# A change to a kernel

A Trainium2 kernel in Tile. Each change is traced through the code before it is run; then its result is given, and at the end why.

## The inputs

From the reference program:

~~~python
D_MODEL = 1024
BATCH = 1
SEQ = 1024
DEPTH = 2
A_HEADS = 4
A_KEY_DIM = 128
A_VAL_DIM = 128
A_KEY_WIDTH = A_HEADS * A_KEY_DIM
A_WIDTH = A_HEADS * A_VAL_DIM
HGRN_CHUNK = 64
B_WIDTH = D_MODEL - A_WIDTH
B_BLOCKS = 8
B_BLOCK_DIM = B_WIDTH // B_BLOCKS
B_CONV = 4
RG_C = 8.0
C_HEADS = 16
C_HEAD_DIM = D_MODEL // C_HEADS
Q_BLOCK = 128
D_FF = 2816
FFN_CONV = 3
EPS = 1e-6
N_EVEN = (DEPTH + 1) // 2
N_ODD = DEPTH // 2
EVEN_SIZES = (A_KEY_WIDTH, A_KEY_WIDTH, A_WIDTH, A_WIDTH, B_WIDTH, B_WIDTH)
EVEN_IN = sum(EVEN_SIZES)
ODD_SIZES = (D_MODEL, D_MODEL, D_MODEL, C_HEADS)
ODD_IN = sum(ODD_SIZES)
kernel_name = 'hybrid_hgrn2_rglru_fox_convffn'
_drawn_inputs = setup_inputs
def setup_inputs(seed: int = 0) -> dict:
    key = jax.random.key(seed)
    ks = jax.random.split(key, 20)
    f32 = jnp.float32
    nrm = jax.random.normal
    a0 = jax.random.uniform(ks[11], (N_EVEN, B_WIDTH), f32, 0.9 ** (1.0 / RG_C), 0.999 ** (1.0 / RG_C))
    return {
        'x': nrm(ks[0], (BATCH, SEQ, D_MODEL), f32),
        'norm_gains': 1.0 + 0.1 * nrm(ks[1], (DEPTH, 4, D_MODEL), f32),
        'even_w_in': nrm(ks[2], (N_EVEN, D_MODEL, EVEN_IN), f32) * D_MODEL ** -0.5,
        'hgrn_lb_logits': 0.1 * nrm(ks[3], (DEPTH + 1, A_KEY_WIDTH), f32),
        'hgrn_norm': 1.0 + 0.1 * nrm(ks[4], (N_EVEN, A_WIDTH), f32),
        'rg_conv_w': nrm(ks[5], (N_EVEN, B_CONV, B_WIDTH), f32) * B_CONV ** -0.5,
        'rg_conv_b': 0.01 * nrm(ks[6], (N_EVEN, B_WIDTH), f32),
        'rg_wa': nrm(ks[7], (N_EVEN, B_BLOCKS, B_BLOCK_DIM, B_BLOCK_DIM), f32) * B_BLOCK_DIM ** -0.5,
        'rg_ba': 0.01 * nrm(ks[8], (N_EVEN, B_WIDTH), f32),
        'rg_wx': nrm(ks[9], (N_EVEN, B_BLOCKS, B_BLOCK_DIM, B_BLOCK_DIM), f32) * B_BLOCK_DIM ** -0.5,
        'rg_bx': 0.01 * nrm(ks[10], (N_EVEN, B_WIDTH), f32),
        'rg_lambda': jnp.log(a0) - jnp.log1p(-a0),
        'even_w_out': nrm(ks[12], (N_EVEN, A_WIDTH + B_WIDTH, D_MODEL), f32) * (A_WIDTH + B_WIDTH) ** -0.5,
        'odd_w_in': nrm(ks[13], (N_ODD, D_MODEL, ODD_IN), f32) * D_MODEL ** -0.5,
        'fox_f_bias': jax.random.uniform(ks[14], (N_ODD, C_HEADS), f32, 1.0, 5.0),
        'odd_w_out': nrm(ks[15], (N_ODD, D_MODEL, D_MODEL), f32) * D_MODEL ** -0.5,
        'ffn_w_up': nrm(ks[16], (DEPTH, D_MODEL, 2 * D_FF), f32) * D_MODEL ** -0.5,
        'ffn_conv_w': nrm(ks[17], (DEPTH, FFN_CONV, 2 * D_FF), f32) * FFN_CONV ** -0.5,
        'ffn_conv_b': 0.01 * nrm(ks[18], (DEPTH, 2 * D_FF), f32),
        'ffn_w_down': nrm(ks[19], (DEPTH, D_FF, D_MODEL), f32) * D_FF ** -0.5,
    }
def setup_inputs(seed=0):
    import zlib
    import numpy as np
    out = dict(_drawn_inputs(seed))
    spreads = {}
    factors = {'hgrn_lb_logits': 8.0, 'rg_ba': 34.946, 'rg_bx': 25.755, 'ffn_conv_b': 4.76}
    for name, (base, spread) in spreads.items():
        noise = np.random.default_rng([zlib.crc32(name.encode()), seed]).standard_normal(out[name].shape)
        drawn = base * np.exp(spread * noise) if base else spread * noise
        out[name] = __import__('jax').numpy.asarray(drawn.astype(out[name].dtype))
    for name, factor in factors.items():
        out[name] = (out[name] * factor).astype(out[name].dtype)
    return out
~~~

## The kernel

This version passes the check below. Parts that the changes do not touch are left out, as marked.

~~~python
from contextlib import ExitStack
import concourse.bass as bass
import concourse.tile as tile
from concourse import mybir
from concourse.masks import make_identity
from concourse._compat import with_exitstack
F32 = mybir.dt.float32
F32R = mybir.dt.float32r
I32 = mybir.dt.int32
BF16 = mybir.dt.bfloat16
U8 = mybir.dt.uint8
AF = mybir.ActivationFunctionType
ALU = mybir.AluOpType
AX = mybir.AxisListType
PSUM = bass.MemoryType.PSUM
DRAM = bass.MemoryType.DRAM
P = 128
D = 1024
T = 1024
KT = D // P
HT = 512
NH = T // HT
DFF = 2816
FT = DFF // P
EPS = 1e-6
NEG = -3.0e38
NSLOT = 23
NHALF = 11
PASSES = ((0, 1), (2,), (3,))
@with_exitstack
def hybrid_kernel(
    ctx: ExitStack,
    tc: tile.TileContext,
    x: bass.AP,
    norm_gains: bass.AP,
# ... lines 36 to 54 left out
):
    nc = tc.nc
    act, dve, pe, pool = nc.scalar, nc.vector, nc.tensor, nc.gpsimd
    const = ctx.enter_context(tc.tile_pool(name="const", bufs=1))
    dram = ctx.enter_context(tc.tile_pool(name="dram", bufs=1, space=DRAM))
    hpool = ctx.enter_context(tc.tile_pool(name="hpool", bufs=4))
    spool = ctx.enter_context(tc.tile_pool(name="spool", bufs=NSLOT))
    mpool = ctx.enter_context(tc.tile_pool(name="mpool", bufs=NHALF))
    rawp = ctx.enter_context(tc.tile_pool(name="rawp", bufs=3))
    wp = ctx.enter_context(tc.tile_pool(name="wp", bufs=4))
    small = ctx.enter_context(tc.tile_pool(name="small", bufs=3))
    psp = ctx.enter_context(tc.tile_pool(name="psp", bufs=2, space=PSUM))
    low = [False]
    def slot(name, shape=(P, D), dt=F32):
        return spool.tile(list(shape), dt, tag="s4", name=name)
    def half_slot(name, shape=(P, HT), dt=F32):
        return mpool.tile(list(shape), dt, tag="s2", name=name)
    def bank(name):
        return psp.tile([P, HT], F32, tag="b4", name=name, bufs=4)
    def pj():
        return psp.tile([P, HT], F32, tag="pj", name="pj")
    def tr():
        return psp.tile([P, 4, P], F32, tag="tr", name="tr")
    def scoped(name, bufs, space=None):
        kw = {} if space is None else {"space": space}
        return tc.tile_pool(name=name, bufs=bufs, reuse_waits="tile", **kw)
    x_rows = [x[0, t * P : (t + 1) * P, :] for t in range(8)]
    out_rows = [out[0, t * P : (t + 1) * P, :] for t in range(8)]
    mids = [
        [dram.tile([P, D], F32, tag=f"mid{i}_{t}", name=f"mid{i}_{t}") for t in range(8)]
        for i in range(3)
    ]
    ident = const.tile([P, P], F32, name="ident")
    make_identity(nc, ident)
    def rsqrt(v, n, tagp):
        y = small.tile([P, n], F32, tag=f"ry{n}", name=f"ry_{tagp}")
        c = small.tile([P, n], F32, tag=f"rc{n}", name=f"rc_{tagp}")
        dve.tensor_scalar(
            out=y.bitcast(I32), in0=v.bitcast(I32), scalar1=-0.5, scalar2=float(0x5F3759DF),
            op0=ALU.mult, op1=ALU.add,
        )
        for _ in range(3):
            dve.tensor_tensor(out=c, in0=y, in1=y, op=ALU.mult)
            dve.scalar_tensor_tensor(out=c, in0=c, scalar=-0.5, in1=v, op0=ALU.mult, op1=ALU.mult)
            dve.scalar_tensor_tensor(out=y, in0=c, scalar=1.5, in1=y, op0=ALU.add, op1=ALU.mult)
        return y
    def log1p_into(o, e, tmp, tmp2):
        dve.tensor_scalar(out=tmp, in0=e, scalar1=2.0, scalar2=None, op0=ALU.add)
        dve.reciprocal(out=tmp, in_=tmp)
        dve.tensor_tensor(out=tmp, in0=tmp, in1=e, op=ALU.mult)
        dve.tensor_tensor(out=tmp2, in0=tmp, in1=tmp, op=ALU.mult)
        dve.tensor_scalar(out=o, in0=tmp2, scalar1=1.0 / 15.0, scalar2=None, op0=ALU.mult)
        for n in (13, 11, 9, 7, 5, 3):
            dve.scalar_tensor_tensor(out=o, in0=o, scalar=1.0 / n, in1=tmp2, op0=ALU.add, op1=ALU.mult)
        dve.scalar_tensor_tensor(out=o, in0=o, scalar=1.0, in1=tmp, op0=ALU.add, op1=ALU.mult)
    def load_split(src, a, alloc=None):
        b = HT // a
        raw = rawp.tile([P, a, b], F32, tag="raw", name="raw")
        nc.sync.dma_start(out=raw, in_=src)
        if alloc is None:
            hl = wp.tile([P, 2, a, b], F32R, tag="hl", name="hl")
        else:
            hl = alloc([P, 2, a, b])
        act.copy(hl[:, 0], raw)
        (pool if low[0] else dve).tensor_tensor(out=hl[:, 1], in0=raw, in1=hl[:, 0].bitcast(F32), op=ALU.subtract)
        return hl
    def split(hi, lo, src):
        act.copy(hi, src)
        dve.tensor_tensor(out=lo, in0=src, in1=hi.bitcast(F32), op=ALU.subtract)
    def mm3(o, wh, wl, xh, xl, start, stop):
        pe.matmul(o, wh, xh, start=start, stop=False)
        pe.matmul(o, wh, xl, start=False, stop=False)
        pe.matmul(o, wl, xh, start=False, stop=stop)
    def load_cols(w, c0, alloc=None):
        wr = w[:, c0 : c0 + P].rearrange("(k p) c -> p k c", p=P)
        return [load_split(wr[:, 4 * i : 4 * i + 4, :], 4, alloc) for i in range(2)]
    def proj_steps(o, wt, h, half):
        hh, hl = h[half]
        for k in range(KT):
            w = wt[k // 4]
            mm3(o, w[:, 0, k % 4], w[:, 1, k % 4], hh[:, k, :], hl[:, k, :], k == 0, k == KT - 1)
            yield
    def proj_cols(o, wt, h, half):
        for _ in proj_steps(o, wt, h, half):
            pass
    def new_h():
        return [
            tuple(hpool.tile([P, KT, HT], F32R, tag="hT", name=f"h{s}{i}") for s in "hl")
            for i in range(NH)
        ]
    def gain_bcast(l, i):
        gs = []
        for n in range(2):
            g = half_slot(f"gain{l}{i}")
            nc.gpsimd.dma_start(out=g, in_=norm_gains[l, i, n * HT : (n + 1) * HT].partition_broadcast(P))
            gs.append(g)
        return gs
    def moments(n, parts):
        ss = small.tile([P, n], F32, tag=f"m{n}", name="ss")
        srcs = parts if isinstance(parts, list) else [parts]
        if len(srcs) == 2:
            dve.tensor_tensor(out=ss, in0=srcs[0], in1=srcs[1], op=ALU.add)
            dve.tensor_scalar(out=ss, in0=ss, scalar1=1.0 / D, scalar2=EPS, op0=ALU.mult, op1=ALU.add)
        else:
            dve.tensor_scalar(out=ss, in0=srcs[0], scalar1=1.0 / D, scalar2=EPS, op0=ALU.mult, op1=ALU.add)
        return rsqrt(ss, n, "m")
    def norm_rows(xts, g, inplace=False):
        n = len(xts)
        ss = small.tile([P, n], F32, tag=f"ss{n}", name="ss")
# ... lines 164 to 177 left out
    def turn_rows(ts, hts, h):
        for t, ht in zip(ts, hts):
            hh, hl = h[t // 4]
            c0 = (t % 4) * P
            for q in range(2):
                tp = tr()
                for k in range(4):
                    pe.transpose(tp[:, k, :], ht[:, (4 * q + k) * P : (4 * q + k + 1) * P], ident)
                split(hh[:, 4 * q : 4 * q + 4, c0 : c0 + P], hl[:, 4 * q : 4 * q + 4, c0 : c0 + P], tp)
    def pre_norm(ts, xts, g, h):
        turn_rows(ts, norm_rows(xts, g), h)
    def tok_proj(half, tiles, wsrc, xsrc, gpost, dst, tail, early, passes=((0, 1, 2, 3),), beside=None, part=None, kept={}):
        nk = len(tiles)
        ss0 = small.tile([P, 4], F32, tag="ss0", name="ss0")
        ss1 = small.tile([P, 4], F32, tag="ss1", name="ss1")
        def product(nh, acc, ks):
            for k in ks:
                w = kept[k] if nh and k in kept else load_split(wsrc(k, nh), 1)
                if beside and nh == 0:
                    beside(k)
                at = tiles[k]
                for tt, o in acc.items():
                    ah = at[:, 0, tt * P : (tt + 1) * P]
                    al = at[:, 1, tt * P : (tt + 1) * P]
                    mm3(o, ah, al, w[:, 0, 0], w[:, 1, 0], k == ks[0], k == ks[-1])
# ... lines 203 to 209 left out
        def squares(tts):
            for tt in tts:
                y1[tt] = slot("y1")
                if part:
                    dve.tensor_tensor(out=y1[tt][:, :HT], in0=acc[tt], in1=part[tt], op=ALU.add)
                    acc[tt] = y1[tt][:, :HT]
                act.activation(out=y1[tt][:, HT:], in_=acc[tt], func=AF.Square, accum_out=ss1[:, tt : tt + 1])
        def gains(tts):
            for tt in tts:
                dve.tensor_tensor(out=y1[tt][:, HT:], in0=acc[tt], in1=gpost[1], op=ALU.mult)
        for ps in passes:
# ... lines 221 to 229 left out
            for n in range(0, len(ps), 2):
                tts = ps[n : n + 2]
                xts = []
                if not early:
                    squares(tts)
                cols = slice(tts[0], tts[-1] + 1)
                rs = moments(len(tts), [ss0[:, cols], ss1[:, cols]])
                if not early:
                    gains(tts)
                for i, tt in enumerate(tts):
                    xt = slot("xt")
                    nc.sync.dma_start(out=xt, in_=xsrc[4 * half + tt])
                    y, r = y1[tt], rs[:, i : i + 1]
                    for cs, src in ((slice(0, HT), y0[tt]), (slice(HT, D), y[:, HT:])):
                        dve.scalar_tensor_tensor(
                            out=y[:, cs], in0=src, scalar=r, in1=xt[:, cs], op0=ALU.mult, op1=ALU.add
                        )
                    if len(tts) == 1:
                        nc.scalar.dma_start(out=dst[4 * half + tt][:, :HT], in_=y[:, :HT])
                        nc.sync.dma_start(out=dst[4 * half + tt][:, HT:], in_=y[:, HT:])
                    else:
                        nc.sync.dma_start(out=dst[4 * half + tt], in_=y)
                    xts.append(y)
                tail([4 * half + tt for tt in tts], xts)
    def tail_to(hn, g):
        return lambda ts, xts: pre_norm(ts, xts, g, hn)
    def ffn(l, h, xsrc, dst, tail):
        gpost = gain_bcast(l, 3)
        cw = cws[l]
        for half in range(NH):
            acts = []
            for f in range(FT):
                low[0] = f < 4
                conv = []
                for s in range(2):
                    c = s * FT + f
                    wt = load_cols(ffn_w_up[l], c * P)
                    u = pj()
                    proj_cols(u, wt, h, half)
                    y = half_slot("cv")
                    act.activation(
                        out=y, in_=u, func=AF.Identity, scale=cw[:, 2, c : c + 1], bias=cw[:, 3, c : c + 1]
                    )
                    for d in (1, 2):
# ... lines 274 to 278 left out
                        if half:
# ... lines 280 to 282 left out
                            )
                    if not half:
                        dve.tensor_copy(halo[:, c, :], u[:, HT - 2 :])
                    conv.append(y)
                gt, vl = conv
                act.activation(out=gt, in_=gt, func=AF.Gelu_apprx_tanh)
                dve.tensor_tensor(out=gt, in0=gt, in1=vl, op=ALU.mult)
                a = slot("act", (P, 2, HT), F32R)
                split(a[:, 0], a[:, 1], gt)
                acts.append(a)
            wsrc = lambda k, nh: ffn_w_down[l, k * P : (k + 1) * P, nh * HT : (nh + 1) * HT].unsqueeze(1)
            if l == 0 or half == 0:
                tok_proj(half, acts, wsrc, xsrc, gpost, dst, tail, True)
                continue
            room = [hpool.tile([P, 4, 2, 1, HT], F32R, tag="hT", name="wk") for _ in range(4)]
            kept = {}
            def keep(k):
                if k < 16:
                    kept[k] = load_split(wsrc(k, 1), 1, lambda shape: room[k // 4][:, k % 4])
            tok_proj(half, acts, wsrc, xsrc, gpost, dst, tail, False, passes=PASSES, beside=keep, kept=kept)
    lb1 = const.tile([P, 4], F32, name="lb1")
    lbm = const.tile([P, 4], F32, name="lbm")
    vec = const.tile([P, 48], F32, name="vec")
    sp8 = const.tile([P, 4], F32, name="sp8")
    sp8n = const.tile([P, 4], F32, name="sp8n")
    cws = [const.tile([P, 4, 2 * FT], F32, name=f"cw{l}") for l in range(2)]
    fb = const.tile([16, 1], F32, name="fb")
    halo = const.tile([P, 2 * FT, 2], F32, name="halo")
    rh = const.tile([P, 4, 3], F32, name="rh")
    mask = const.tile([P, 4, P], U8, name="mask")
    rst = const.tile([P, HT], BF16, name="rst")
    cmask = const.tile([P, P], U8, name="cmask")
    negs = const.tile([P, P], F32, name="negs")
    bdw = [const.tile([P, P], F32, name=f"bd{n}") for n in range(2)]
    hg = vec[:, 12:16]
    cvw = vec[:, 16:32].rearrange("p (r h) -> p r h", r=4)
    cvb = vec[:, 32:36]
    rba = vec[:, 36:40]
    rbx = vec[:, 40:44]
    later = []
    def after(n, fn):
        later.append([n, fn])
    def run_later(force=False):
        for it in later:
            it[0] -= 1
        while later:
            due = [it for it in later if force or it[0] <= 0]
            if not due:
                break
            for it in due:
                later.remove(it)
                it[1]()
    def mixer_vectors():
        vt = half_slot("vt", (P, P))
        pool.memset(vt, 0.0)
        srcs = [
# ... lines 339 to 350 left out
        tv = tr()[:, 0, :]
        pe.transpose(tv, vt, ident)
        dve.tensor_copy(vec, tv[:, :48])
        lbv = vec[:, 0:12].rearrange("p (r h) -> p r h", r=3)
        mx = small.tile([P, 4], F32, tag="mx", name="mx", bufs=1)
        dve.tensor_tensor(out=mx, in0=lbv[:, 0], in1=lbv[:, 1], op=ALU.max)
        dve.tensor_tensor(out=mx, in0=mx, in1=lbv[:, 2], op=ALU.max)
        ex = small.tile([P, 3, 4], F32, tag="ex", name="ex", bufs=1)
        for i in range(3):
            dve.tensor_tensor(out=ex[:, i], in0=lbv[:, i], in1=mx, op=ALU.subtract)
        act.activation(out=ex, in_=ex, func=AF.Exp)
        dve.tensor_tensor(out=mx, in0=ex[:, 0], in1=ex[:, 1], op=ALU.add)
        dve.tensor_tensor(out=mx, in0=mx, in1=ex[:, 2], op=ALU.add)
        dve.reciprocal(out=mx, in_=mx)
        dve.tensor_tensor(out=lb1, in0=ex[:, 0], in1=mx, op=ALU.mult)
        dve.tensor_scalar(out=lbm, in0=lb1, scalar1=-1.0, scalar2=1.0, op0=ALU.mult, op1=ALU.add)
    def decay_vectors():
        lam = vec[:, 44:48]
        e = small.tile([P, 4], F32, tag="se", name="se", bufs=1)
        a1 = small.tile([P, 4], F32, tag="sa", name="sa", bufs=1)
        a2 = small.tile([P, 4], F32, tag="sb", name="sb", bufs=1)
        dve.scalar_tensor_tensor(out=e, in0=lam, scalar=-1.0, in1=lam, op0=ALU.mult, op1=ALU.min)
        act.activation(out=e, in_=e, func=AF.Exp)
        log1p_into(sp8, e, a1, a2)
        dve.tensor_scalar(out=a1, in0=lam, scalar1=-1.0, scalar2=0.0, op0=ALU.mult, op1=ALU.max)
        dve.scalar_tensor_tensor(out=sp8, in0=sp8, scalar=2.0, in1=a1, op0=ALU.mult, op1=ALU.add)
        dve.tensor_scalar(out=sp8, in0=sp8, scalar1=8.0, scalar2=None, op0=ALU.mult)
        dve.tensor_scalar(out=sp8n, in0=sp8, scalar1=-1.0, scalar2=None, op0=ALU.mult)
    def conv_vectors():
        for l in range(2):
            for j in range(2):
                ct = half_slot("ct", (P, P))
                pool.memset(ct, 0.0)
                for i in range(2):
                    tap = 2 * j + i
                    s = ffn_conv_w[l, tap] if tap < 3 else ffn_conv_b[l]
                    nc.gpsimd.dma_start(
                        out=ct[i * 2 * FT : (i + 1) * 2 * FT, :], in_=s.rearrange("(f p) -> f p", p=P)
                    )
                def turn(l=l, j=j, ct=ct):
                    tv = tr()[:, 0, :]
                    pe.transpose(tv, ct, ident)
                    dve.tensor_copy(
                        cws[l][:, 2 * j : 2 * j + 2, :], tv[:, : 4 * FT].rearrange("p (i f) -> p i f", i=2)
                    )
                after(16 + 4 * l + 2 * j, turn)
        nc.gpsimd.dma_start(out=fb, in_=fox_f_bias.rearrange("o c -> c o"))
    w_in = even_w_in[0]
    mix = [[None] * NH for _ in range(8)]
    h = new_h()
    scz = [half_slot("scz", (P, 4, P)) for _ in range(NH)]
    for w in bdw:
        pool.memset(w, 0.0)
    def masks():
        mtmp = half_slot("mtmp", (P, 2, 64))
        pool.memset(mtmp, 1.0)
        pool.affine_select(
# ... lines 408 to 413 left out
        )
        for i in range(4):
            dve.tensor_copy(mask[:, i, :], mtmp.rearrange("p a b -> p (a b)"))
        for z in scz:
            pool.memset(z, 0.0)
    def hgrn_blocks(hd):
        fgs, k1s, kts, qs_, vs_, sgs_ = (slot(n, (P, NH, HT)) for n in ("fg", "k1", "kt", "q", "v", "sg"))
        lb_c, lbm_c = lb1[:, hd : hd + 1], lbm[:, hd : hd + 1]
        kts, vs_ = (t.rearrange("p h (a b) -> p h a b", b=P) for t in (kts, vs_))
        prev = [None]
        def forget(half, o):
            fg, k1 = fgs[:, half], k1s[:, half]
            kh = half_slot("s")
            act.activation(out=fg, in_=o, func=AF.Sigmoid)
            dve.tensor_scalar(out=fg, in0=fg, scalar1=lbm_c, scalar2=lb_c, op0=ALU.mult, op1=ALU.add)
            dve.tensor_scalar(out=kh, in0=fg, scalar1=-1.0, scalar2=1.0, op0=ALU.mult, op1=ALU.add)
            act.activation(out=fg, in_=fg, func=AF.Ln)
            b = half_slot("s")
            dve.tensor_tensor_scan(b, rst, fg, 0.0, ALU.mult, ALU.add)
            act.activation(out=fg, in_=b, func=AF.Exp)
            act.activation(out=k1, in_=b, func=AF.Exp, scale=-1.0)
            dve.tensor_tensor(out=k1, in0=k1, in1=kh, op=ALU.mult)
            b3 = b.rearrange("p (n c) -> p n c", c=64)
            dve.tensor_tensor(out=b3, in0=b3[:, :, 63:64].to_broadcast([P, 8, 64]), in1=b3, op=ALU.subtract)
            act.activation(out=b, in_=b, func=AF.Exp)
            dve.tensor_tensor(out=kh, in0=kh, in1=b, op=ALU.mult)
            def turn():
                kT = tr()
                for i in range(4):
                    pe.transpose(kT[:, i, :], kh[:, i * P : (i + 1) * P], ident)
                act.copy(kts[:, half], kT)
            after(26, turn)
        def query(half, o):
            q = qs_[:, half]
            act.activation(out=q, in_=o, func=AF.Sigmoid)
            dve.tensor_tensor(out=q, in0=o, in1=q, op=ALU.mult)
            dve.tensor_tensor(out=q, in0=q, in1=fgs[:, half], op=ALU.mult)
        def value(half, o):
            vT = half_slot("s")
            act.copy(vT, o)
            def turn():
                t = tr()
                for i in range(4):
                    pe.transpose(t[:, i, :], vT[:, i * P : (i + 1) * P], ident)
                act.copy(vs_[:, half], t)
            after(4, turn)
        def gate(half, o):
            act.activation(out=sgs_[:, half], in_=o, func=AF.Sigmoid)
            after(4, lambda: scores(half))
        def scores(half):
            fg, k1, q, kt, v = fgs[:, half], k1s[:, half], qs_[:, half], kts[:, half], vs_[:, half]
            st = tr()
            for i in range(4):
                cs = slice(i * P, (i + 1) * P)
                pe.matmul(st[:, i, :], k1[:, cs], q[:, cs], start=True, stop=True)
            sc = scz[half]
            dve.copy_predicated(sc, mask, st)
            ups = [bank("u").rearrange("p (a b) -> p a b", b=P) for _ in range(2)]
            for n in range(8):
                r0 = 64 * (n % 2)
                pe.matmul(
                    ups[n % 2][:, n // 2, :], kt[r0 : r0 + 64, n // 2, :], v[r0 : r0 + 64, n // 2, :],
                    start=True, stop=True,
                )
            states = []
            for n in range(8):
                states.append(prev[0])
                if n % 4 == 0:
                    sg4 = half_slot("S", (P, 4, P))
                s = sg4[:, n % 4, :]
                u = ups[n % 2][:, n // 2, :]
                if prev[0] is None:
                    dve.tensor_copy(s, u)
                else:
                    dve.scalar_tensor_tensor(
                        out=s, in0=prev[0], scalar=fg[:, 64 * n + 63 : 64 * n + 64], in1=u,
                        op0=ALU.mult, op1=ALU.add,
                    )
                prev[0] = s
            after(8, lambda: combine(half, states))
        def combine(half, states):
            q, v, sg, sc = qs_[:, half], vs_[:, half], sgs_[:, half], scz[half]
            om = bank("om").rearrange("p (a b) -> p a b", b=P)
            for i in range(4):
                pe.matmul(om[:, i, :], sc[:, i, :], v[:, i, :], start=True, stop=False, skip_group_check=True)
                for e2 in range(2):
                    s = states[2 * i + e2]
                    if s is None:
                        continue
                    c0 = i * P + 64 * e2
                    pe.matmul(
                        om[64 * e2 : 64 * e2 + 64, i, :], q[:, c0 : c0 + 64], s,
                        start=False, stop=(e2 == 1), skip_group_check=True,
                    )
            on = half_slot("on", (P, 4, P))
            act.activation(out=on, in_=om, func=AF.Square)
            ss = small.tile([P, 4], F32, tag="ss4", name="ss4")
            dve.tensor_reduce(out=ss, in_=on, axis=AX.X, op=ALU.add)
            dve.tensor_scalar(out=ss, in0=ss, scalar1=1.0 / P, scalar2=EPS, op0=ALU.mult, op1=ALU.add)
            rs = rsqrt(ss, 4, "hg")
            dve.tensor_tensor(out=on, in0=om, in1=rs.unsqueeze(2).to_broadcast([P, 4, P]), op=ALU.mult)
            def finish():
                oT = tr()
                for i in range(4):
                    pe.transpose(oT[:, i, :], on[:, i, :], ident)
                dve.scalar_tensor_tensor(
                    out=sg, in0=oT.rearrange("p a b -> p (a b)"), scalar=hg[:, hd : hd + 1], in1=sg,
                    op0=ALU.mult, op1=ALU.mult,
                )
                m = mix[hd][half] = slot("mix", (P, 2, HT), F32R)
                split(m[:, 0], m[:, 1], sg)
            after(10, finish)
        return [(512, forget), (0, query), (1024, value), (1536, gate)]
    hs = {}
    def rg_x(c):
        cc = slice(c, c + 1)
        for w, src in zip(bdw, (rg_wa, rg_wx)):
            for i in range(2):
                nc.gpsimd.dma_start(out=w[64 * i : 64 * i + 64, 64 * i : 64 * i + 64], in_=src[0, 2 * c + i])
        xfs, gas, gxs, hhs = (slot(n, (P, NH, HT)) for n in ("xf", "ga", "gx", "hs"))
        def conv(half, o):
            xf = xfs[:, half]
            act.activation(out=xf, in_=o, func=AF.Identity, scale=cvw[:, 3, cc], bias=cvb[:, cc])
            for d in (1, 2, 3):
                wcol = cvw[:, 3 - d, cc]
                dve.scalar_tensor_tensor(
                    out=xf[:, d:], in0=o[:, : HT - d], scalar=wcol, in1=xf[:, d:], op0=ALU.mult, op1=ALU.add
                )
                if half:
                    dve.scalar_tensor_tensor(
                        out=xf[:, :d], in0=rh[:, c, 3 - d :], scalar=wcol, in1=xf[:, :d],
                        op0=ALU.mult, op1=ALU.add,
                    )
            if not half:
                dve.tensor_copy(rh[:, c, :], o[:, HT - 3 :])
            after(14, lambda: gates(half))
        def gates(half):
            xf = xfs[:, half]
            ra, ix = gas[:, half], gxs[:, half]
            for gt, w, bias in ((ra, bdw[0], rba), (ix, bdw[1], rbx)):
                gp = bank("gp")
                pe.matmul(gp, w, xf, start=True, stop=True)
                act.activation(out=gt, in_=gp, func=AF.Sigmoid, bias=bias[:, cc])
            dve.tensor_tensor(out=ix, in0=ix, in1=xf, op=ALU.mult)
            a = xf
            act.activation(out=a, in_=ra, func=AF.Exp, scale=sp8n[:, cc])
            act.activation(out=ra, in_=ra, func=AF.Tanh, scale=sp8[:, cc])
            w = half_slot("s")
            dve.tensor_tensor(out=w, in0=a, in1=a, op=ALU.mult)
            dve.scalar_tensor_tensor(out=w, in0=w, scalar=1.0, in1=ra, op0=ALU.add, op1=ALU.mult)
            act.activation(out=w, in_=w, func=AF.Sqrt)
            dve.tensor_tensor(out=w, in0=w, in1=ix, op=ALU.mult)
            hh = hhs[:, half]
            dve.tensor_tensor_scan(hh, a, w, hhs[:, 0, HT - 1 : HT] if half else 0.0, ALU.mult, ALU.add)
            hs[c, half] = hh
        return [(2048, conv)]
    def rg_y(c):
        def gelu(half, o):
            gy = half_slot("s")
            act.activation(out=gy, in_=o, func=AF.Gelu_apprx_tanh)
            dve.tensor_tensor(out=gy, in0=gy, in1=hs.pop((c, half)), op=ALU.mult)
            m = mix[4 + c][half] = slot("mix", (P, 2, HT), F32R)
            split(m[:, 0], m[:, 1], gy)
        return [(2560, gelu)]
    def block(evac, halves, wt):
        for half in halves:
            o = pj()
            for _ in proj_steps(o, wt, h, half):
                run_later()
            evac(half, o)
    g = gain_bcast(0, 0)
    pool.memset(rst, 1.0)
    pool.memset(rst.rearrange("p (n c) -> p n c", c=64)[:, :, 0:1], 0.0)
    xts = []
    for t in range(8):
        xt = slot("xt")
        nc.sync.dma_start(out=xt, in_=x_rows[t])
        xts.append(xt)
    order = [(hgrn_blocks, 1), (hgrn_blocks, 2), (hgrn_blocks, 3)]
    order += [(fn, c) for c in range(4) for fn in (rg_x, rg_y)]
    with tc.manual_schedule(engines={nc.tensor.engine}):
        ts = lambda n: range(2 * n, 2 * n + 2)
        rows = lambda n: norm_rows(xts[2 * n : 2 * n + 2], g, True)
        for n in range(2):
            turn_rows(ts(n), rows(n), h)
        rest = [rows(n) for n in (2, 3)]
        mixer_vectors()
        blocks = hgrn_blocks(0)
        low[0] = True
        ws = [load_cols(w_in, col, None if n < 2 else lambda s: slot("w0", s, F32R)) for n, (col, _) in enumerate(blocks)]
        low[0] = False
        masks()
        for half in range(NH):
            for n, (col, evac) in enumerate(blocks):
                block(evac, [half], ws[n])
                if half == 0 and n in (2, 3):
                    turn_rows(ts(n), rest[n - 2], h)
        for fn, i in order:
            if fn is hgrn_blocks and i == 1:
                conv_vectors()
                decay_vectors()
            for col, evac in fn(i):
                block(evac, range(NH), load_cols(w_in, col + i * P))
        run_later(True)
    h2 = new_h()
    gpost = gain_bcast(0, 1)
    tail = tail_to(h2, gain_bcast(0, 2))
    for half in range(NH):
        tok_proj(
            half, [mix[k][half] for k in range(8)],
            lambda k, nh: even_w_out[0, k * P : (k + 1) * P, nh * HT : (nh + 1) * HT].unsqueeze(1),
            x_rows, gpost, mids[0], tail, half == 0,
        )
    h3 = new_h()
    w_in1 = odd_w_in[0]
    od = [[dram.tile([P, HT], F32, tag=f"od{j}_{i}", name=f"od{j}_{i}") for i in range(NH)] for j in range(8)]
    qa = dram.tile([16, 4, T], F32, tag="qa", name="qa")
    ka = dram.tile([16, 4, T], F32, tag="ka", name="ka")
    zd = dram.tile([16, T], F32, tag="zd", name="zd")
    gs = {}
    def gate_setup():
        segs = slot("segs", (P, 8, P))
        gs["seg"] = [segs[:, i, :] for i in range(8)]
        gs["crs"] = slot("crs", (P, 5, P), F32R)
        ones, pfx = gs["seg"][5], gs["seg"][6]
        prefix = pfx.rearrange("p (a b) -> p a b", b=8)
        wf = gs["wf"] = slot("wf", (P, KT, P), F32R)
        wr = rawp.tile([P, KT, 16], F32, tag="raw", name="wfr")
        nc.sync.dma_start(out=wr, in_=w_in1[:, 3072:3088].rearrange("(k p) c -> p k c", p=P))
        pool.memset(wf.bitcast(F32), 0.0)
        split(wf[:, :, 0:16], wf[:, :, 32:48], wr)
        pool.memset(ones, 1.0)
        pool.memset(prefix, 1.0)
# ... lines 647 to 655 left out
        pool.tensor_copy(onr, ones)
        for dst, r0 in ((qa, 0), (ka, 2)):
            for i in range(2):
                nc.sync.dma_start(out=dst[:, r0 + i, :].rearrange("h (s c) -> h s c", c=P), in_=onr.bitcast(F32))
    def gate_logits(half):
        wf = gs["wf"]
        o = pj()
        hh, hl = h3[half]
        for k in range(KT):
            pe.matmul(o, wf[:, k, :], hh[:, k, :], start=(k == 0), stop=False)
            pe.matmul(o, wf[:, k, :], hl[:, k, :], start=False, stop=(k == KT - 1))
        zt = half_slot("zt", (16, HT))
        act.copy(zt, o[32:48, :])
        dve.scalar_tensor_tensor(out=zt, in0=o[0:16, :], scalar=fb, in1=zt, op0=ALU.add, op1=ALU.add)
        nc.sync.dma_start(out=zd[:, half * HT : (half + 1) * HT], in_=zt)
    def gate_sums():
        z, e, s1, s2, ls, ones = gs["seg"][:6]
        nc.sync.dma_start(out=z, in_=zd.rearrange("h (s c) -> (h s) c", c=P))
        dve.scalar_tensor_tensor(out=e, in0=z, scalar=-1.0, in1=z, op0=ALU.mult, op1=ALU.min)
        act.activation(out=e, in_=e, func=AF.Exp)
        log1p_into(ls, e, s1, s2)
        dve.tensor_scalar(out=z, in0=z, scalar1=0.0, scalar2=None, op0=ALU.min)
        dve.scalar_tensor_tensor(out=ls, in0=ls, scalar=-2.0, in1=z, op0=ALU.mult, op1=ALU.add)
        dve.tensor_tensor_scan(s1, ones, ls, 0.0, ALU.mult, ALU.add)
    def gate_rows():
        s1, pfx, c, crs = gs["seg"][2], gs["seg"][6], gs["seg"][7], gs["crs"]
        off = pj()
        pe.matmul(off[:, 0:2], pfx, s1[:, P - 2 : P], start=True, stop=True)
        offs = small.tile([P, 1], F32, tag="offs", name="offs", bufs=1)
        dve.tensor_copy(offs, off[:, 1:2])
        for n, (sign, dst, r0) in enumerate(((1.0, qa, 2), (-1.0, ka, 0))):
# ... lines 687 to 699 left out
    bufs = {}
    def qkv_slots(par, nm):
        if (par, nm) not in bufs:
            if nm == "v":
                bufs[par, nm] = [slot("v", (P, 8, P), F32R) for _ in range(2)]
            else:
                bufs[par, nm] = [[slot(f"{nm}{n}", (P, T), F32R) for _ in range(2)] for n in range(2)]
        return bufs[par, nm]
    MINE = [slice(0, 64), slice(64, 128)]
    def evac_q(j, half, o):
        cs = slice(half * HT, (half + 1) * HT)
        q1, q2 = proj[j]["q"]
        for i in range(2):
            mine, oth = MINE[i], MINE[1 - i]
            act.mul(q1[i][mine, cs], o[mine, :], 0.125)
            nc.sync.dma_start(out=q1[i][oth, cs].bitcast(F32), in_=q1[i][mine, cs].bitcast(F32))
            dve.scalar_tensor_tensor(
                out=q2[i][0:64, cs], in0=o[mine, :], scalar=0.125,
                in1=q1[i][mine, cs].bitcast(F32), op0=ALU.mult, op1=ALU.subtract,
            )
    def evac_k(j, half, o):
        cs = slice(half * HT, (half + 1) * HT)
        k1, k2 = proj[j]["k"]
        for i in range(2):
            mine, oth = MINE[i], MINE[1 - i]
            act.copy(k1[i][mine, cs], o[mine, :])
            nc.sync.dma_start(out=k2[i][0:64, cs].bitcast(F32), in_=k1[i][mine, cs].bitcast(F32))
            dve.tensor_tensor(
                out=k1[i][oth, cs], in0=o[mine, :], in1=k1[i][mine, cs].bitcast(F32), op=ALU.subtract
            )
    def evac_v(j, half, o):
        vT = half_slot("vT")
        act.copy(vT, o)
        vs = proj[j]["v"]
        def finish():
            t = tr() if j == 7 else pj().rearrange("p (a b) -> p a b", b=P)
            for i in range(4):
                pe.transpose(t[:, i, :], vT[:, i * P : (i + 1) * P], ident)
            kb = slice(4 * half, 4 * half + 4)
            for i in range(2):
                mine, oth = MINE[i], MINE[1 - i]
                split(vs[i][:, kb, mine], vs[i][:, kb, oth], t[:, :, mine])
            if half:
                proj[j]["ready"] = True
        after(4, finish)
    EVAC = {"q": evac_q, "k": evac_k, "v": evac_v}
    COL = {"q": 0, "k": D, "v": 2 * D}
    def project(j, order):
        pr = proj[j] = {"ready": False, "scores": False}
        ws = {}
        def fetch(nm):
            alloc = None
            if j == 0 and nm == "v":
                alloc = lambda shape: slot("w0", shape, F32R)
            ws[nm] = load_cols(w_in1, COL[nm] + j * P, alloc)
            pr[nm] = qkv_slots(j % 2, nm)
# ... lines 756 to 758 left out
        for nm, half in order:
# ... lines 760 to 770 left out
    def aug(j):
        for nm, src in (("q", qa), ("k", ka)):
            for i in range(2):
                nc.sync.dma_start(out=proj[j][nm][1][i][64:68, :].bitcast(F32), in_=src[2 * j + i])
    GORD = [(0, 0), (1, 3), (0, 1), (1, 2), (1, 1), (0, 2), (1, 0), (0, 3)]
    GLAST = [(0, 0), (1, 1), (1, 0), (0, 1), (1, 3), (0, 2), (1, 2), (0, 3)]
    LOOK, LOOKLAST = 3, 6
    def attention():
# ... lines 779 to 796 left out
        def score(gi, b, c0):
# ... lines 798 to 803 left out
            if c0 == 0:
                st["nm"] = small.tile([P, 2], F32, tag="nm", name="nm", bufs=6)
                st["sm"] = small.tile([P, 2], F32, tag="sm", name="sm", bufs=6)
# ... lines 807 to 889 left out
    EARLY = 2
    def load_mix(half, j):
        m = ms[half][j] = slot("m1", (P, 2, HT), F32R)
        oj = rawp.tile([P, HT], F32, tag="raw", name="oj")
        nc.sync.dma_start(out=oj, in_=od[j][half])
        act.copy(m[:, 0], oj)
        pool.tensor_tensor(out=m[:, 1], in0=oj, in1=m[:, 0].bitcast(F32), op=ALU.subtract)
    def w_out1(k, nh):
        return odd_w_out[0, k * P : (k + 1) * P, nh * HT : (nh + 1) * HT].unsqueeze(1)
# ... lines 899 to 901 left out
        def fetch():
            t0, k = turns[len(ready)]
            if t0 == 0:
                load_mix(0, k)
            ready.append(load_split(w_out1(k, 1), 1))
# ... lines 907 to 923 left out
    def fill():
        for j in range(1, 8):
            yield from project(j, [(nm, half) for nm in "qkv" for half in range(NH)])
        for _ in early_out():
            run_later()
            yield
    filler = fill()
    done = [0]
    def more(n=1):
        for _ in range(n):
            if next(filler, 0) == 0:
                return False
            done[0] += 1
        return True
    first = project(0, [(nm, half) for half in range(NH) for nm in "qkv"])
    manual = ExitStack()
    AHEAD = 20
    g3 = gain_bcast(1, 0)
    def tail_attention(ts, xts):
        hts = norm_rows(xts, g3)
        if ts[0] >= 4:
            if ts[0] == 4:
                low[0] = True
                gate_setup()
                manual.enter_context(tc.manual_schedule(engines={nc.tensor.engine}))
            for _ in range(AHEAD if ts[0] == 4 else 24 - AHEAD):
                next(first)
            if ts[0] == 6:
                gate_logits(0)
        turn_rows(ts, hts, h3)
# ... lines 954 to 988 left out
    for half in range(NH):
# ... lines 990 to 995 left out
_INS = [
# ... lines 997 to 1000 left out
_OUTS = [((1, 1024, 1024), "float32")]
def kernel(**inputs):
# ... lines 1003 to 1009 left out
    for name in _INS:
        a = _np.ascontiguousarray(inputs[name])
        arrays[f"in_{name}_dram"] = a
        args.append(nc.dram_tensor(f"in_{name}_dram", a.shape, _mybir.dt.from_np(a.dtype), kind="ExternalInput").ap())
    for i, (shape, dtype) in enumerate(_OUTS):
        dt = _mybir.dt.from_np(_np.dtype(dtype))
        args.append(nc.dram_tensor(f"out_{i}_dram", shape, dt, kind="ExternalOutput").ap())
# ... lines 1017 to 1022 left out
~~~

## The check

Each version is built for the chip and then run in the instruction-level simulator with its race detector on. The run must end, and the outputs must be finite and agree with the reference within bounds. A version can fail by a data race, a semaphore race, a deadlock, NaN or inf, wrong values, a read of memory that it has not written, or a refusal by the build. The simulator fills memory that was never written with NaN and refuses most reads of bytes that still belong to an earlier tile. Tile gives a tile its slot at its first write; tiles of one tag take their slots in the order in which the code first writes them, while other ready work may be reordered; a deadlock over slots is found when the kernel is built. The race detector takes semaphore waits and drains, with what follows from them, as order. Queue order serves between TensorE's matmuls and transposes, except in the row-tile case below; on another engine it does not order a compute instruction's write after an earlier compute instruction's read, whatever the distance. It also counts as data races, when nothing orders them, two engines on one PSUM bank and 32-partition quadrant, reads included; two matmuls from different row tiles of one tiling mode into one bank and quadrant; and two Pool instructions in which different Q7 cores both read or both write the same 16 partitions, the cores being counted from each operand's start partition. A wait on an engine's compute instruction covers its earlier compute instructions. Most reads of SBUF or PSUM bytes last written under another tensor's name are refused, padding included.

## Change 1, to the kernel above

~~~diff
--- before.py
+++ after.py
@@ -26,6 +26,7 @@
 NEG = -3.0e38
 NSLOT = 23
 NHALF = 11
+KDEL, SDEL, GDEL = 16, 4, 7
 PASSES = ((0, 1), (2,), (3,))
 @with_exitstack
 def hybrid_kernel(
@@ -300,11 +301,11 @@
                 if k < 16:
                     kept[k] = load_split(wsrc(k, 1), 1, lambda shape: room[k // 4][:, k % 4])
             tok_proj(half, acts, wsrc, xsrc, gpost, dst, tail, False, passes=PASSES, beside=keep, kept=kept)
-    lb1 = const.tile([P, 4], F32, name="lb1")
-    lbm = const.tile([P, 4], F32, name="lbm")
+    fgc = const.tile([P, 3, 4], F32, name="fgc")
+    hvec = const.tile([P, 16], F32, name="hvec")
     vec = const.tile([P, 48], F32, name="vec")
-    sp8 = const.tile([P, 4], F32, name="sp8")
-    sp8n = const.tile([P, 4], F32, name="sp8n")
+    sph = const.tile([P, 4], F32, name="sph")
+    spn = const.tile([P, 4], F32, name="spn")
     cws = [const.tile([P, 4, 2 * FT], F32, name=f"cw{l}") for l in range(2)]
     fb = const.tile([16, 1], F32, name="fb")
     halo = const.tile([P, 2 * FT, 2], F32, name="halo")
@@ -314,11 +315,9 @@
     cmask = const.tile([P, P], U8, name="cmask")
     negs = const.tile([P, P], F32, name="negs")
     bdw = [const.tile([P, P], F32, name=f"bd{n}") for n in range(2)]
-    hg = vec[:, 12:16]
+    hg, rba, rbx = (hvec[:, 4 * i : 4 * i + 4] for i in range(3))
     cvw = vec[:, 16:32].rearrange("p (r h) -> p r h", r=4)
     cvb = vec[:, 32:36]
-    rba = vec[:, 36:40]
-    rbx = vec[:, 40:44]
     later = []
     def after(n, fn):
         later.append([n, fn])
@@ -362,8 +361,11 @@
         dve.tensor_tensor(out=mx, in0=ex[:, 0], in1=ex[:, 1], op=ALU.add)
         dve.tensor_tensor(out=mx, in0=mx, in1=ex[:, 2], op=ALU.add)
         dve.reciprocal(out=mx, in_=mx)
-        dve.tensor_tensor(out=lb1, in0=ex[:, 0], in1=mx, op=ALU.mult)
-        dve.tensor_scalar(out=lbm, in0=lb1, scalar1=-1.0, scalar2=1.0, op0=ALU.mult, op1=ALU.add)
+        dve.tensor_tensor(out=mx, in0=ex[:, 0], in1=mx, op=ALU.mult)
+        for i, (a, b) in enumerate(((0.5, 0.5), (-0.5, 0.5), (0.5, -0.5))):
+            dve.tensor_scalar(out=fgc[:, i], in0=mx, scalar1=a, scalar2=b, op0=ALU.mult, op1=ALU.add)
+        for dst, src in ((hg, vec[:, 12:16]), (rba, vec[:, 36:40]), (rbx, vec[:, 40:44])):
+            dve.tensor_scalar(out=dst, in0=src, scalar1=0.5, scalar2=None, op0=ALU.mult)
     def decay_vectors():
         lam = vec[:, 44:48]
         e = small.tile([P, 4], F32, tag="se", name="se", bufs=1)
@@ -371,11 +373,11 @@
         a2 = small.tile([P, 4], F32, tag="sb", name="sb", bufs=1)
         dve.scalar_tensor_tensor(out=e, in0=lam, scalar=-1.0, in1=lam, op0=ALU.mult, op1=ALU.min)
         act.activation(out=e, in_=e, func=AF.Exp)
-        log1p_into(sp8, e, a1, a2)
+        log1p_into(sph, e, a1, a2)
         dve.tensor_scalar(out=a1, in0=lam, scalar1=-1.0, scalar2=0.0, op0=ALU.mult, op1=ALU.max)
-        dve.scalar_tensor_tensor(out=sp8, in0=sp8, scalar=2.0, in1=a1, op0=ALU.mult, op1=ALU.add)
-        dve.tensor_scalar(out=sp8, in0=sp8, scalar1=8.0, scalar2=None, op0=ALU.mult)
-        dve.tensor_scalar(out=sp8n, in0=sp8, scalar1=-1.0, scalar2=None, op0=ALU.mult)
+        dve.scalar_tensor_tensor(out=sph, in0=sph, scalar=2.0, in1=a1, op0=ALU.mult, op1=ALU.add)
+        dve.tensor_scalar(out=sph, in0=sph, scalar1=4.0, scalar2=None, op0=ALU.mult)
+        dve.tensor_scalar(out=spn, in0=sph, scalar1=-1.0, scalar2=None, op0=ALU.mult)
     def conv_vectors():
         for l in range(2):
             for j in range(2):
@@ -417,37 +419,44 @@
         for z in scz:
             pool.memset(z, 0.0)
     def hgrn_blocks(hd):
-        fgs, k1s, kts, qs_, vs_, sgs_ = (slot(n, (P, NH, HT)) for n in ("fg", "k1", "kt", "q", "v", "sg"))
-        lb_c, lbm_c = lb1[:, hd : hd + 1], lbm[:, hd : hd + 1]
-        kts, vs_ = (t.rearrange("p h (a b) -> p h a b", b=P) for t in (kts, vs_))
+        tiles = {}
+        c0, c1, n1 = (fgc[:, i, hd : hd + 1] for i in range(3))
         prev = [None]
+        def both(nm):
+            if nm not in tiles:
+                tiles[nm] = slot(nm, (P, NH, HT))
+            return tiles[nm]
         def forget(half, o):
-            fg, k1 = fgs[:, half], k1s[:, half]
-            kh = half_slot("s")
-            act.activation(out=fg, in_=o, func=AF.Sigmoid)
-            dve.tensor_scalar(out=fg, in0=fg, scalar1=lbm_c, scalar2=lb_c, op0=ALU.mult, op1=ALU.add)
-            dve.tensor_scalar(out=kh, in0=fg, scalar1=-1.0, scalar2=1.0, op0=ALU.mult, op1=ALU.add)
+            act.activation(out=both("fg")[:, half], in_=o, func=AF.Tanh, scale=0.5)
+            if not half:
+                return
+            fg, k1, kh, b = (both(nm).rearrange("p h c -> p (h c)") for nm in ("fg", "k1", "kh", "b"))
+            dve.tensor_scalar(out=kh, in0=fg, scalar1=n1, scalar2=c1, op0=ALU.mult, op1=ALU.add)
+            dve.tensor_scalar(out=fg, in0=fg, scalar1=c1, scalar2=c0, op0=ALU.mult, op1=ALU.add)
             act.activation(out=fg, in_=fg, func=AF.Ln)
-            b = half_slot("s")
-            dve.tensor_tensor_scan(b, rst, fg, 0.0, ALU.mult, ALU.add)
+            for cs in (slice(0, HT), slice(HT, T)):
+                dve.tensor_tensor_scan(b[:, cs], rst, fg[:, cs], 0.0, ALU.mult, ALU.add)
             act.activation(out=fg, in_=b, func=AF.Exp)
             act.activation(out=k1, in_=b, func=AF.Exp, scale=-1.0)
             dve.tensor_tensor(out=k1, in0=k1, in1=kh, op=ALU.mult)
             b3 = b.rearrange("p (n c) -> p n c", c=64)
-            dve.tensor_tensor(out=b3, in0=b3[:, :, 63:64].to_broadcast([P, 8, 64]), in1=b3, op=ALU.subtract)
+            dve.tensor_tensor(out=b3, in0=b3[:, :, 63:64].to_broadcast([P, 16, 64]), in1=b3, op=ALU.subtract)
             act.activation(out=b, in_=b, func=AF.Exp)
             dve.tensor_tensor(out=kh, in0=kh, in1=b, op=ALU.mult)
-            def turn():
+            def turn(half):
                 kT = tr()
                 for i in range(4):
-                    pe.transpose(kT[:, i, :], kh[:, i * P : (i + 1) * P], ident)
-                act.copy(kts[:, half], kT)
-            after(26, turn)
+                    pe.transpose(kT[:, i, :], both("kh")[:, half, i * P : (i + 1) * P], ident)
+                act.copy(both("kt")[:, half], kT.rearrange("p a b -> p (a b)"))
+            after(KDEL, lambda: turn(0))
+            after(KDEL + 2, lambda: turn(1))
         def query(half, o):
-            q = qs_[:, half]
-            act.activation(out=q, in_=o, func=AF.Sigmoid)
-            dve.tensor_tensor(out=q, in0=o, in1=q, op=ALU.mult)
-            dve.tensor_tensor(out=q, in0=q, in1=fgs[:, half], op=ALU.mult)
+            q = both("q")[:, half]
+            act.activation(out=q, in_=o, func=AF.Tanh, scale=0.5)
+            dve.scalar_tensor_tensor(out=q, in0=q, scalar=1.0, in1=o, op0=ALU.add, op1=ALU.mult)
+            if half:
+                q, fg = both("q"), both("fg")
+                dve.scalar_tensor_tensor(out=q, in0=q, scalar=0.5, in1=fg, op0=ALU.mult, op1=ALU.mult)
         def value(half, o):
             vT = half_slot("s")
             act.copy(vT, o)
@@ -455,13 +464,14 @@
                 t = tr()
                 for i in range(4):
                     pe.transpose(t[:, i, :], vT[:, i * P : (i + 1) * P], ident)
-                act.copy(vs_[:, half], t)
+                act.copy(both("v")[:, half], t.rearrange("p a b -> p (a b)"))
             after(4, turn)
         def gate(half, o):
-            act.activation(out=sgs_[:, half], in_=o, func=AF.Sigmoid)
-            after(4, lambda: scores(half))
+            act.activation(out=both("sg")[:, half], in_=o, func=AF.Tanh, scale=0.5)
+            after(SDEL, lambda: scores(half))
         def scores(half):
-            fg, k1, q, kt, v = fgs[:, half], k1s[:, half], qs_[:, half], kts[:, half], vs_[:, half]
+            fg, k1, q, kt, v = (both(nm)[:, half] for nm in ("fg", "k1", "q", "kt", "v"))
+            kt, v = (t.rearrange("p (a b) -> p a b", b=P) for t in (kt, v))
             st = tr()
             for i in range(4):
                 cs = slice(i * P, (i + 1) * P)
@@ -492,7 +502,8 @@
                 prev[0] = s
             after(8, lambda: combine(half, states))
         def combine(half, states):
-            q, v, sg, sc = qs_[:, half], vs_[:, half], sgs_[:, half], scz[half]
+            q, sg, sc = both("q")[:, half], both("sg")[:, half], scz[half]
+            v = both("v")[:, half].rearrange("p (a b) -> p a b", b=P)
             om = bank("om").rearrange("p (a b) -> p a b", b=P)
             for i in range(4):
                 pe.matmul(om[:, i, :], sc[:, i, :], v[:, i, :], start=True, stop=False, skip_group_check=True)
@@ -517,11 +528,14 @@
                 for i in range(4):
                     pe.transpose(oT[:, i, :], on[:, i, :], ident)
                 dve.scalar_tensor_tensor(
-                    out=sg, in0=oT.rearrange("p a b -> p (a b)"), scalar=hg[:, hd : hd + 1], in1=sg,
-                    op0=ALU.mult, op1=ALU.mult,
+                    out=sg, in0=sg, scalar=1.0, in1=oT.rearrange("p a b -> p (a b)"), op0=ALU.add, op1=ALU.mult
                 )
                 m = mix[hd][half] = slot("mix", (P, 2, HT), F32R)
-                split(m[:, 0], m[:, 1], sg)
+                g_c = hg[:, hd : hd + 1]
+                act.mul(m[:, 0], sg, g_c)
+                dve.scalar_tensor_tensor(
+                    out=m[:, 1], in0=sg, scalar=g_c, in1=m[:, 0].bitcast(F32), op0=ALU.mult, op1=ALU.subtract
+                )
             after(10, finish)
         return [(512, forget), (0, query), (1024, value), (1536, gate)]
     hs = {}
@@ -530,7 +544,7 @@
         for w, src in zip(bdw, (rg_wa, rg_wx)):
             for i in range(2):
                 nc.gpsimd.dma_start(out=w[64 * i : 64 * i + 64, 64 * i : 64 * i + 64], in_=src[0, 2 * c + i])
-        xfs, gas, gxs, hhs = (slot(n, (P, NH, HT)) for n in ("xf", "ga", "gx", "hs"))
+        xfs, gas, gxs, ws = (slot(n, (P, NH, HT)) for n in ("xf", "ga", "gx", "w"))
         def conv(half, o):
             xf = xfs[:, half]
             act.activation(out=xf, in_=o, func=AF.Identity, scale=cvw[:, 3, cc], bias=cvb[:, cc])
@@ -546,38 +560,36 @@
                     )
             if not half:
                 dve.tensor_copy(rh[:, c, :], o[:, HT - 3 :])
-            after(14, lambda: gates(half))
+            after(GDEL, lambda: gates(half))
         def gates(half):
-            xf = xfs[:, half]
-            ra, ix = gas[:, half], gxs[:, half]
-            for gt, w, bias in ((ra, bdw[0], rba), (ix, bdw[1], rbx)):
+            for gts, w, bias in ((gas, bdw[0], rba), (gxs, bdw[1], rbx)):
                 gp = bank("gp")
-                pe.matmul(gp, w, xf, start=True, stop=True)
-                act.activation(out=gt, in_=gp, func=AF.Sigmoid, bias=bias[:, cc])
-            dve.tensor_tensor(out=ix, in0=ix, in1=xf, op=ALU.mult)
-            a = xf
-            act.activation(out=a, in_=ra, func=AF.Exp, scale=sp8n[:, cc])
-            act.activation(out=ra, in_=ra, func=AF.Tanh, scale=sp8[:, cc])
-            w = half_slot("s")
+                pe.matmul(gp, w, xfs[:, half], start=True, stop=True)
+                act.activation(out=gts[:, half], in_=gp, func=AF.Tanh, scale=0.5, bias=bias[:, cc])
+            if not half:
+                return
+            ra, ix, a, w = (t.rearrange("p h c -> p (h c)") for t in (gas, gxs, xfs, ws))
+            dve.scalar_tensor_tensor(out=ix, in0=ix, scalar=1.0, in1=a, op0=ALU.add, op1=ALU.mult)
+            act.activation(out=a, in_=ra, func=AF.Exp, scale=spn[:, cc], bias=spn[:, cc])
+            act.activation(out=ra, in_=ra, func=AF.Tanh, scale=sph[:, cc], bias=sph[:, cc])
             dve.tensor_tensor(out=w, in0=a, in1=a, op=ALU.mult)
             dve.scalar_tensor_tensor(out=w, in0=w, scalar=1.0, in1=ra, op0=ALU.add, op1=ALU.mult)
             act.activation(out=w, in_=w, func=AF.Sqrt)
-            dve.tensor_tensor(out=w, in0=w, in1=ix, op=ALU.mult)
-            hh = hhs[:, half]
-            dve.tensor_tensor_scan(hh, a, w, hhs[:, 0, HT - 1 : HT] if half else 0.0, ALU.mult, ALU.add)
-            hs[c, half] = hh
+            dve.scalar_tensor_tensor(out=w, in0=w, scalar=0.5, in1=ix, op0=ALU.mult, op1=ALU.mult)
+            dve.tensor_tensor_scan(ix, a, w, 0.0, ALU.mult, ALU.add)
+            hs[c] = gxs
         return [(2048, conv)]
     def rg_y(c):
         def gelu(half, o):
             gy = half_slot("s")
             act.activation(out=gy, in_=o, func=AF.Gelu_apprx_tanh)
-            dve.tensor_tensor(out=gy, in0=gy, in1=hs.pop((c, half)), op=ALU.mult)
+            dve.tensor_tensor(out=gy, in0=gy, in1=hs[c][:, half], op=ALU.mult)
             m = mix[4 + c][half] = slot("mix", (P, 2, HT), F32R)
             split(m[:, 0], m[:, 1], gy)
         return [(2560, gelu)]
-    def block(evac, halves, wt):
+    def block(evac, halves, wt, new=pj):
         for half in halves:
-            o = pj()
+            o = new()
             for _ in proj_steps(o, wt, h, half):
                 run_later()
             evac(half, o)
@@ -613,7 +625,7 @@
                 conv_vectors()
                 decay_vectors()
             for col, evac in fn(i):
-                block(evac, range(NH), load_cols(w_in, col + i * P))
+                block(evac, range(NH), load_cols(w_in, col + i * P), (lambda: bank("py")) if fn is rg_y else pj)
         run_later(True)
     h2 = new_h()
     gpost = gain_bcast(0, 1)
~~~

### Trace

1. The diff, hunk by hunk.
 - Constants: `KDEL, SDEL, GDEL = 16, 4, 7`.
 - Const tiles: `lb1`, `lbm`, `sp8`, `sp8n` become `fgc` [P,3,4], `hvec` [P,16], `sph`, `spn`.
 - `hg`, `rba`, `rbx` become views of `hvec`.
 - `mixer_vectors`: fills `fgc` and `hvec`.
 - `decay_vectors`: factor 4.0 in place of 8.0.
 - `hgrn_blocks`: six up-front slots become lazy `both(nm)` slots (tag s4), and `kh` and `b` move from s2 to s4. `forget` does most work only at half 1, and `query` multiplies by `fg` only at half 1.
 - `turn`: two deferred calls, at KDEL and KDEL+2.
 - `scores`, `combine`, `finish`: views through `both`. The gate is Tanh and the split is an `act.mul` plus one DVE instruction.
 - `rg_x`: `hs` becomes `w`, `gates` joins the halves, and `hs[c]` replaces `hs[c, half]`.
 - `rg_y`: reads `hs[c][:, half]`.
 - `block`: takes `new`, and `rg_y` uses `bank("py")` (tag b4).

2. New constants: who writes them before the first read? `fgc[:, i]` is written for i = 0, 1, 2 in `mixer_vectors`, as 0.5+0.5·lb, 0.5−0.5·lb and −0.5+0.5·lb. `hg`, `rba` and `rbx` cover columns 0 to 11 of `hvec`, each written by `dve.tensor_scalar(out=dst, in0=src, scalar1=0.5, ...)`. Columns 12 to 15 are unwritten, and no printed line reads them. `mixer_vectors()` is called before `blocks = hgrn_blocks(0)`, so these bytes are ready.

3. Algebra of the forget gate. Sigmoid(x) = 0.5·(1+tanh(x/2)), so f = lb + (1−lb)·sigmoid = (0.5+0.5·lb) + (0.5−0.5·lb)·t. The line `scalar1=c1, scalar2=c0` gives that. `kh` = n1·t + c1 = (0.5−0.5·lb)(1−t) = 1−f. `kh` is computed before `fg` is overwritten in place, so both formulas read t. The values agree with the old ones once both halves have been through `forget`.

4. Does the deferred work for heads 1 to 3 meet its data? There the code runs `block(evac, range(NH), ...)`, so each column does half 0 and then half 1, with 8 `run_later` calls per half.
 - `forget(1)` registers `turn(0)` at 16 and `turn(1)` at 18.
 - Query uses steps 1 to 16, so `turn(0)` falls on its last step and `turn(1)` on the second step of value.
 - `gate(0)` comes after 40 steps and `scores(0)` at 44, inside the gate column's half 1.
 - By then `k1`, `kh`, `kt`, `v` and the scaled `q` exist.

 For these heads the order holds.

5. Head 0 runs differently. Its loop is not in any hunk: `for half in range(NH): for n, (col, evac) in enumerate(blocks): block(evac, [half], ws[n])`. Here half is the outer loop. The calls in order are forget(0), query(0), value(0), gate(0), then forget(1), query(1), value(1), gate(1). The question is whether anything deferred from half 0 needs the tail of `forget`, which now runs only at half 1.

6. Trip by trip for head 0, half 0.
 - n=0: eight steps, then `forget(0)` writes `both("fg")[:, 0]` with Tanh and leaves at `if not half: return`. No `k1`, `kh` or `b` is made and no `turn` is registered.
 - n=1: `query(0)` writes `q[:, 0]` as (t+1)·o. The multiplication by 0.5·fg is skipped, since `if half:` is false.
 - n=2: `value(0)` registers its own turn at 4.
 - n=3: at the fourth step that turn writes `v[:, 0]`. After step 8 `gate(0)` writes `sg[:, 0]` and calls `after(SDEL, lambda: scores(half))` with SDEL = 4.
 - `turn_rows` follows for n = 2 and 3, and it calls no `run_later`.

7. Next, half 1, n=0. `block` loops `for _ in proj_steps(o, wt, h, half): run_later()`, with eight yields for KT = 8. The counter of `scores(0)` goes 3, 2, 1, 0, so it is due on the fourth step. `evac(half, o)`, which is `forget(1)`, comes only after the eighth. So `scores(0)` is traced four steps before `forget(1)`.

8. What `scores(0)` reads at that point. The first line is `(both(nm)[:, half] for nm in ("fg", "k1", "q", "kt", "v"))`. For "fg", "q" and "v" the tiles exist. For "k1" and "kt" the test `if nm not in tiles` holds, so `both` makes new tiles with no write to them. Then comes `pe.matmul(st[:, i, :], k1[:, cs], q[:, cs], ...)` for i = 0 to 3, reading `k1[:, 0]`. The only printed writers of `k1` are the Exp and the multiply in the tail of `forget(1)`, which come later in the code. The `ups` matmuls likewise read `kt`, whose writer `turn(0)` is registered only in `forget(1)`, 16 steps further on.

9. Could scheduling rescue it? Dependencies come from the traced accesses in order. A read traced before the write is a write-after-read edge at most, never a read-after-write. TensorE is also under `tc.manual_schedule`, so its instructions stay as written. No printed line memsets a `slot` tile. The read is therefore of a tile that has no bytes of its own yet, on every schedule.

10. Was this safe before? Previously `forget(0)` computed `k1` at once and registered `turn` at 26. Query, value and gate of half 0 use 24 steps, and `scores(0)` is due at 28, so `kt` was written at 26. The diff keeps SDEL at 4, so nothing pushes `scores(0)` past half 1.

11. Further damage in the same call, were the read let through: `q[:, 0]` lacks its 0.5·fg factor, and `scalar=fg[:, 64 * n + 63 : ...]` uses tanh values in place of the decay. These come after the read in step 8.

12. Remaining places, RG-LRU. `gates(0)` runs on the seventh step of conv's half 1. `gates(1)` runs on the seventh step of `rg_y` half 0, and `hs[c] = gxs` is set before `gelu(0)`, which follows step 8. Exp with scale `spn` and bias `spn` gives −4·sp·(1+t), equal to −8·sp·sigmoid. The scan over 1024 columns from 0.0 replaces the chained pair. This closes as correct.

13. Operands. `act.mul(m[:, 0], sg, g_c)` uses a [P,1] scale, a pointer operand that the Trainium skill allows on ScalarE. `dve.scalar_tensor_tensor` in `finish` has one PSUM input, `oT`, within the skill's limit of one PSUM tensor input for VectorE. `bank("py")` is a [P, HT] fp32 tile, one bank, in a tag that already has four.

14. Weighing. The certain fault is in head 0: `scores(0)` reads `k1` and then `kt` before any write. Slots are given at first write, so the build could also object there, or the late slot order could stall, but the nature of the fault is a read of memory never written. The forecast is a failure on that read, at the `st` matmul on `k1`.

Verdict before the run: it reads memory that it has not written, or goes out of bounds (chance of passing: 3 in 100).

### Result

The version read memory that it had not written, or went out of bounds.

~~~text
RuntimeError: Attempt to read data for sbuf tensor k1_571 (id: 88) accessed memory that's uninitialized
~~~

## Trying a fix

Step 8 found it: `k1_571` is the tile `both("k1")` hands to head 0's `scores(0)` before `forget(1)` has written it. The repair makes head 0 run column by column, as step 4's heads do, which also supplies `kt`, the scaled `q` and the decay.

~~~diff
--- before.py
+++ after.py
@@ -616,9 +616,10 @@
         low[0] = False
         masks()
-        for half in range(NH):
-            for n, (col, evac) in enumerate(blocks):
+        for n, (col, evac) in enumerate(blocks):
+            for half in range(NH):
                 block(evac, [half], ws[n])
-                if half == 0 and n in (2, 3):
-                    turn_rows(ts(n), rest[n - 2], h)
+                if n == 0 and half == 0:
+                    for m in (2, 3):
+                        turn_rows(ts(m), rest[m - 2], h)
         for fn, i in order:
             if fn is hgrn_blocks and i == 1:
~~~

Head 0 now reaches `forget(1)` at step 16, `turn(0)` at 32, `query(1)` at 32 and `scores(0)` at 60. Rows 4 to 7 are turned before any half 1 block reads them. Slots remain a risk: tag s2 peaks near 10 of 11, with two `scz`, four `ct`, one `on` and three `S`. Tag s4 stays below 23. A value error hidden by the first fault is the other risk. Chance of passing: 86 in 100.

The patched version passed the check.

The pass confirms the reading in the cause, in simulation; the patched version was not run on a chip. The patch cures the fault: every read in `scores(0)` now follows its write. It gives up head 0's half-outer order, so only `forget(0)`'s block precedes the turns of rows 4 to 7. "Tag s4 stays below 23" is a partly guessed count: `norm_rows` is mostly left out. The half-outer order could be kept, for head 0, with the decay and its turn in each `forget` and the factor 0.5·fg in each `query`.

## Why change 1 failed

The check refuses most reads of memory that the program has not written, this matmul's read of `k1` among them, and a tile that `both` has only just created holds no bytes of its own. In the earlier kernel `forget(0)` wrote `k1` itself, and its turn came at 26 steps, before `scores(0)` at 28.

A chip would be harmed too (not run): by the code the matmul would use leftover bytes, with `q` unscaled and `fg` still holding tanh.

The trace in hindsight. Steps 5 to 8 decided it. The recounts hold: 16 and 18 against 44 for heads 1 to 3, counted from `forget(1)`, and 26 against 28 in the earlier kernel, counted from `forget(0)`. One sentence of step 9 is false: "No printed line memsets a `slot` tile". `gate_setup` memsets `wf` and parts of `segs`, which are `slot` tiles; neither is `k1` or `kt`, so the step's conclusion stands. The second fault of step 11, unscaled `q` and tanh values in `fg`, is real by the code but masked by the stop, and the step's last sentence is false for the unscaled `q`, which the same `st` matmul reads; the patched version does not have this fault, since `forget(1)` and `query(1)` now precede `scores(0)`. Step 14 left open a build objection or a stalled slot order; the result settles that the program was built and stopped in simulation on `k1`, the tile forecast. Steps 5 to 8 needed no left-out line.

To carry over. When per-half work is merged to run at the last half, check every caller's loop nest, the one outside the diff included, and count the deferred-call delays of each consumer against the moved write.
